# A change to a kernel

A Trainium2 kernel in Tile for eight cores. Each change is traced through the code before it is run; then its result is given, and at the end why.

## The inputs

From the reference program:

~~~python
D_MODEL = 1024
BATCH = 1
SEQ = 256
DEPTH = 2
HEAD_DIM = 64
CONV_CH = D_MODEL // 4
FOX_HEADS = (D_MODEL // 4) // HEAD_DIM
DIL_HEADS = (D_MODEL // 2) // HEAD_DIM
FOX_W = FOX_HEADS * HEAD_DIM
DIL_W = DIL_HEADS * HEAD_DIM
CONV_K = 31
DIL_CONFIGS = ((128, 1), (512, 4), (2048, 16))
BLK = 128
ROPE_THETA = 10000.0
D_FF = 2816
ALPHA = (2 * DEPTH) ** 0.25
BETA = (8 * DEPTH) ** -0.25
LN_EPS = 1e-5
FORGET_BIAS_CENTER = 3.0
IN_WIDTHS = (CONV_CH, CONV_CH, FOX_W, FOX_W, FOX_W, FOX_HEADS, DIL_W, DIL_W, DIL_W)
IN_COLS = sum(IN_WIDTHS)
SPLIT_POINTS = tuple(int(v) for v in np.cumsum(IN_WIDTHS)[:-1])
kernel_name = "hymba_style_conv_fox_dilated_deepnorm"
_drawn_inputs = setup_float32
def setup_float32(seed: int = 0) -> dict:
    key = jax.random.key(0)
    ks = jax.random.split(key, 12)
    f32 = jnp.float32
    x = jax.random.normal(ks[0], (BATCH, SEQ, D_MODEL), f32)
    w_in = jax.random.normal(ks[1], (DEPTH, D_MODEL, IN_COLS), f32) * D_MODEL ** -0.5
    w_o = jax.random.normal(ks[2], (DEPTH, D_MODEL, D_MODEL), f32) * (D_MODEL ** -0.5) * BETA
    forget_bias = FORGET_BIAS_CENTER + 0.5 * jax.random.normal(ks[3], (DEPTH, FOX_HEADS), f32)
    conv_w = jax.random.normal(ks[4], (DEPTH, CONV_K, CONV_CH), f32) * CONV_K ** -0.5
    conv_b = 0.02 * jax.random.normal(ks[5], (DEPTH, CONV_CH), f32)
    conv_ln_g = 1.0 + 0.02 * jax.random.normal(ks[6], (DEPTH, CONV_CH), f32)
    conv_ln_b = 0.02 * jax.random.normal(ks[7], (DEPTH, CONV_CH), f32)
    ffn_w_in = jax.random.normal(ks[8], (DEPTH, 2, D_MODEL, 2 * D_FF), f32) * D_MODEL ** -0.5
    ffn_w_out = jax.random.normal(ks[9], (DEPTH, 2, D_FF, D_MODEL), f32) * (D_FF ** -0.5) * BETA
    ln_g = 1.0 + 0.02 * jax.random.normal(ks[10], (DEPTH, 3, D_MODEL), f32)
    ln_b = 0.02 * jax.random.normal(ks[11], (DEPTH, 3, D_MODEL), f32)
    return {"x": x, "w_in": w_in, "w_o": w_o, "forget_bias": forget_bias,
            "conv_w": conv_w, "conv_b": conv_b, "conv_ln_g": conv_ln_g,
            "conv_ln_b": conv_ln_b, "ffn_w_in": ffn_w_in, "ffn_w_out": ffn_w_out,
            "ln_g": ln_g, "ln_b": ln_b}
def setup_float32(seed=0):
    import zlib
    import numpy as np
    out = dict(_drawn_inputs(seed))
    spreads = {}
    factors = {'conv_b': 8.0, 'conv_ln_g': 22.221, 'conv_ln_b': 22.446, 'forget_bias': 26.488}
    for name, (base, spread) in spreads.items():
        noise = np.random.default_rng([zlib.crc32(name.encode()), seed]).standard_normal(out[name].shape)
        drawn = base * np.exp(spread * noise) if base else spread * noise
        out[name] = __import__('jax').numpy.asarray(drawn.astype(out[name].dtype))
    for name, factor in factors.items():
        out[name] = (out[name] * factor).astype(out[name].dtype)
    return out
def setup_inputs():
    return {k: jnp.asarray(v).astype(jnp.bfloat16) for k, v in setup_float32(0).items()}
~~~

## The kernel

This version passes the check below.

~~~python
import math
import numpy as np
import ml_dtypes
import concourse.bass as bass
from concourse import mybir
BF = mybir.dt.bfloat16
F32 = mybir.dt.float32
ALU = mybir.AluOpType
AF = mybir.ActivationFunctionType
AX = mybir.AxisListType.X
GROUPS = [list(range(8))]
P = 128
D = 1024
C = 8
SEQ = 256
DEPTH = 2
DFF = 2816
FS = DFF // 8
MT = 3
NT = 16
ALPHA = (2 * DEPTH) ** 0.25
EPS = 1e-5
NEG = -1.0e30
GMIN = -40.0
KC = 31
def input_shard_spec():
    eight = ("core_a", "core_b", "hbm")
    return {
        "ffn_w_out": (None, None, eight, None),
        "forget_bias": (None, ("core_a", "core_b")),
    }
def _bf_consts():
    ident = np.eye(P)
    rt = np.arange(P)
    sel = (rt[:, None] % NT == np.arange(NT)[None, :]).astype(np.float64)
    ones_d = np.full((P, P), 1.0 / D)
    ones_c = np.full((P, P), 1.0 / 256)
    cols = [ident, sel, 0.5 * sel, ones_d, ones_c]
    for half in range(2):
        q = half * P + np.arange(P)[:, None]
        k = np.arange((half + 1) * P)[None, :]
        dist = q - k
        cnt = ((dist >= 0) & (dist <= 128)).astype(int)
        cnt = cnt + ((dist >= 0) & (dist % 4 == 0)) + ((dist >= 0) & (dist % 16 == 0))
        lg = np.where(cnt > 0, np.log(np.maximum(cnt, 1)), NEG)
        hi = lg.astype(ml_dtypes.bfloat16).astype(np.float64)
        lo = np.where(cnt > 0, lg - hi, 0.0)
        causal = np.where(dist >= 0, 0.0, NEG)
        cols += [hi, causal, lo]
    return np.concatenate(cols, axis=1).astype(ml_dtypes.bfloat16)
def _f32_consts():
    inv = 1.0 / (10000.0 ** (np.arange(0, 64, 2, dtype=np.float32) / 64.0))
    ang = np.arange(SEQ, dtype=np.float32)[None, :] * np.concatenate([inv, inv])[:, None].astype(np.float32)
    cos, sin = np.cos(ang), np.sin(ang)
    sin = np.concatenate([-sin[:32], sin[32:]], axis=0)
    cos2 = np.concatenate([cos / 8.0, cos], axis=0)
    sin2 = np.concatenate([sin / 8.0, sin], axis=0)
    j = np.arange(P)
    tri = np.where(j[:, None] <= j[None, :], -1.0, 0.0)
    negones = np.full((P, P), -1.0)
    return np.concatenate([cos2, sin2, tri, negones], axis=1).astype(np.float32)
def kernel(tc, ins, outs):
    nc = tc.nc
    x, out = ins["x"], outs[0]
    pid = nc.partition_id()
    bfc = _bf_consts()
    f32c = _f32_consts()
    bf_dram = nc.inline_tensor(bfc, name="bf_consts")
    f32_dram = nc.inline_tensor(f32c, name="f32_consts")
    from contextlib import ExitStack
    with ExitStack() as st:
        wp = st.enter_context(tc.sbuf_pool(name="weights", bufs=1))
        sb = st.enter_context(tc.sbuf_pool(name="work", bufs=2))
        ps_big = st.enter_context(tc.psum_pool(name="psbig", bufs=4))
        ps_part = st.enter_context(tc.psum_pool(name="pspart", bufs=2))
        ps_ln = st.enter_context(tc.psum_pool(name="psln", bufs=2))
        xs = wp.tile([P, 2, D], BF, name="xs")
        cb = wp.tile([P, bfc.shape[1]], BF, name="cb")
        nc.sync.dma_start(out=xs[:, 0, :], in_=x[0, 0:P, :])
        nc.sync.dma_start(out=cb[:], in_=bf_dram[:, :])
        nc.sync.dma_start(out=xs[:, 1, :], in_=x[0, P:2 * P, :])
        wi, wo = [], []
        def load_ffn(i, pieces):
            l, k = divmod(i, 2)
            t = wp.tile([P, C, 2, MT * P], BF, name=f"wi{i}")
            o = wp.tile([P, MT, D], BF, name=f"wo{i}")
            nc.gpsimd.memset(t[:, :, :, FS:], 0.0)
            nc.gpsimd.memset(o[96:P, 2, :], 0.0)
            src = ins["ffn_w_in"][l, k].rearrange("(c p) f -> p c f", p=P)
            step = C // pieces
            for g in range(2):
                for c0 in range(0, C, step):
                    nc.sync.dma_start(
                        out=t[:, c0:c0 + step, g, 0:FS],
                        in_=src[:, c0:c0 + step, bass.ds(pid * FS + g * DFF, FS)],
                    )
            osrc = ins["ffn_w_out"][l, k]
            nc.sync.dma_start(out=o[:, 0:2, :], in_=osrc[0:2 * P, :].rearrange("(m p) f -> p m f", p=P))
            nc.sync.dma_start(out=o[0:96, 2, :], in_=osrc[2 * P:FS, :])
            wi.append(t)
            wo.append(o)
        NV = 97
        wm, wcv, woa, woy, fbias = [], [], [], [], []
        def load_mixer(l):
            t = wp.tile([P, C, 384 + NV], BF, name=f"wm{l}")
            src = ins["w_in"][l].rearrange("(c p) f -> p c f", p=P)
            head = pid // 2
            segs = [
                (0, 1284 + pid * 64, 64),
                (64, 1796 + pid * 64, 64),
                (256, 512 + head * 64, 64),
                (320, 768 + head * 64, 64),
                (384, 2308 + pid * 64, 64),
                (448, 1024 + pid * 32, 32),
                (480, 1280 + head, 1),
            ]
            for dst, off, n in segs:
                nc.sync.dma_start(out=t[:, :, dst:dst + n], in_=src[:, :, bass.ds(off, n)])
            for b in (0, 64):
                nc.gpsimd.tensor_copy(t[:, :, 128 + b:128 + b + 32], t[:, :, b + 32:b + 64])
                nc.gpsimd.tensor_copy(t[:, :, 128 + b + 32:128 + b + 64], t[:, :, b:b + 32])
            cv = wp.tile([P, C, 512], BF, name=f"wcv{l}")
            nc.sync.dma_start(out=cv[:], in_=src[:, :, 0:512])
            a = wp.tile([P, 2, D], BF, name=f"woa{l}")
            nc.sync.dma_start(out=a[:], in_=ins["w_o"][l, 0:256, :].rearrange("(c p) f -> p c f", p=P))
            y = wp.tile([96, D], BF, name=f"woy{l}")
            nc.sync.dma_start(out=y[0:64, :], in_=ins["w_o"][l, bass.ds(512 + pid * 64, 64), :])
            nc.sync.dma_start(out=y[64:96, :], in_=ins["w_o"][l, bass.ds(256 + pid * 32, 32), :])
            fb = wp.tile([P, 1], BF, name=f"fb{l}")
            nc.sync.dma_start(out=fb[:], in_=ins["forget_bias"][l, :].partition_broadcast(P))
            wm.append(t); wcv.append(cv); woa.append(a); woy.append(y); fbias.append(fb)
        load_ffn(0, 2)
        prow = wp.tile([P, P], BF, name="prow")
        crow = wp.tile([P, P], BF, name="crow")
        nc.vector.memset(prow[:], 0.0)
        nc.vector.memset(crow[:], 0.0)
        nc.scalar.dma_start(out=prow[0:48, :], in_=ins["ln_g"].rearrange("l i (c p) -> (l i c) p", p=P))
        nc.scalar.dma_start(out=prow[48:96, :], in_=ins["ln_b"].rearrange("l i (c p) -> (l i c) p", p=P))
        for n, nm in enumerate(("conv_b", "conv_ln_g", "conv_ln_b")):
            nc.scalar.dma_start(out=prow[96 + 4 * n:100 + 4 * n, :], in_=ins[nm].rearrange("l (c p) -> (l c) p", p=P))
        nc.scalar.dma_start(out=crow[0:124, :], in_=ins["conv_w"].rearrange("l k (c p) -> (l k c) p", p=P))
        cf = wp.tile([P, f32c.shape[1]], F32, name="cf")
        nc.scalar.dma_start(out=cf[:], in_=f32_dram[:, :])
        load_mixer(0)
        load_ffn(1, 1)
        load_ffn(2, 1)
        load_mixer(1)
        load_ffn(3, 1)
        off = 0
        def cbs(n):
            nonlocal off
            v = cb[:, off:off + n]
            off += n
            return v
        ident = cbs(P)
        sel1, selh = cbs(NT), cbs(NT)
        ones_d, ones_c = cbs(P), cbs(P)
        mask_hi, mask_lo = [], []
        for half in range(2):
            w = (half + 1) * P
            mask_hi.append(cbs(2 * w).rearrange("p (h k) -> p h k", h=2))
            mask_lo.append(cbs(w))
        cos_t, sin_t = cf[:, 0:SEQ], cf[:, SEQ:2 * SEQ]
        tri2 = cf[:, 2 * SEQ:2 * SEQ + 2 * P]
        nc.scalar.preload_act_table_set("natural_log_exp_and_others")
        epst = wp.tile([P, 1], F32, name="epst")
        nc.vector.memset(epst[:], EPS)
        one1 = wp.tile([P, 1], F32, name="one1")
        nc.vector.memset(one1[:], 1.0)
        par_ps = ps_big.tile([P, 2, P], BF, name="par_ps", tag="big")
        nc.tensor.transpose(par_ps[:, 0, :], prow[:], ident)
        nc.tensor.transpose(par_ps[:, 1, :], crow[:], ident)
        par = wp.tile([P, P], F32, name="par")
        nc.vector.tensor_copy(par[:], par_ps[:, 0, :])
        cwt = wp.tile([P, DEPTH, 2, KC], BF, name="cwt")
        nc.vector.tensor_copy(
            cwt[:].rearrange("p l c k -> p l k c"),
            par_ps[:, 1, 0:124].rearrange("p (l k c) -> p l k c", l=DEPTH, c=2),
        )
        def ln_par(s):
            return par[:, s * C:(s + 1) * C], par[:, 48 + s * C:48 + (s + 1) * C]
        def bc_in(ap, n):
            return ap.unsqueeze(2).broadcast_to([P, ap.shape[1], n])
        def bc_out(ap, n):
            return ap.unsqueeze(1).broadcast_to([P, n, ap.shape[1]])
        def stats_to(v_mean, v_sq, tagp):
            mean = sb.tile([P, NT], F32, name="mean", tag=tagp + "mean")
            nc.vector.tensor_copy(mean[:], v_mean)
            var = sb.tile([P, NT], F32, name="var", tag=tagp + "var")
            nc.vector.tensor_tensor(var[:], v_mean, mean[:], op=ALU.mult)
            nc.vector.tensor_tensor(var[:], v_sq, var[:], op=ALU.subtract)
            nc.scalar.activation(var[:], var[:], AF.Ln, bias=epst[:])
            rstd = sb.tile([P, NT], F32, name="rstd", tag=tagp + "rstd")
            nc.scalar.activation(rstd[:], var[:], AF.Exp, scale=-0.5)
            return mean, rstd
        def layer_norm_half(s, h, rec, sel, hn_old, y_ps=None):
            first = y_ps is None
            if first:
                y_ps = ps_ln.tile([P, C, NT], F32, name="y_ps", tag="ln")
            for c in range(C):
                nc.tensor.matmul(
                    y_ps[:, c, :], lhsT=rec[:, c * P:(c + 1) * P], rhs=sel,
                    start=first and c == 0, stop=c == C - 1, skip_group_check=True,
                )
            y = sb.tile([P, C, NT], F32, name="y", tag="y")
            nc.vector.scalar_tensor_tensor(y[:], hn_old, ALPHA, y_ps[:], op0=ALU.mult, op1=ALU.add)
            yy = sb.tile([P, 2, C, NT], BF, name="yy", tag="yy")
            nc.scalar.activation(yy[:, 1], y[:], AF.Square)
            nc.vector.tensor_copy(yy[:, 0], y[:])
            st_ps = ps_ln.tile([P, 2, NT], F32, name="st_ps", tag="ln")
            for c in range(C):
                nc.tensor.matmul(st_ps[:], lhsT=ones_d, rhs=yy[:, :, c, :], start=c == 0, stop=c == C - 1)
            mean, rstd = stats_to(st_ps[:, 0, :], st_ps[:, 1, :], "l")
            g, b = ln_par(s)
            nc.vector.tensor_tensor(y[:], y[:], bc_out(mean[:], C), op=ALU.subtract)
            nc.vector.tensor_tensor(y[:], y[:], bc_in(g, NT), op=ALU.mult)
            nc.vector.tensor_tensor(y[:], y[:], bc_out(rstd[:], C), op=ALU.mult)
            hn = sb.tile([P, C, NT], BF, name="hn", tag=f"hn{h}")
            nc.vector.tensor_tensor(hn[:], y[:], bc_in(b, NT), op=ALU.add)
            return hn
        def all_gather(hn, h):
            hT = sb.tile([P, 10, C, NT], BF, name="hT", tag=f"hT{h}")
            nc.vector.memset(hT[:, 0:2], 0.0)
            dst = hT[:, 2:10].rearrange("p s c t -> p s (c t)")
            with tc.collective(replica_groups=GROUPS, shared_outs=[dst], sems=1, stream=f"s{h}") as cc:
                inc = cc.remote_dma_broadcast_einops(
                    dst, hn[:].rearrange("p c t -> p (c t)"), remote_sem=cc.sems[0], repeat="R p f -> S p R f")
                cc.wait_inc(cc.sems[0], inc, acquire=[dst])
            return hT
        def exchange(part, h):
            rec = sb.tile([P, D], BF, name="rec", tag=f"rec{h}")
            with tc.collective(replica_groups=GROUPS, shared_outs=[rec[:]], sems=1, stream=f"s{h}") as cc:
                inc = cc.remote_dma_broadcast_einops(
                    rec[:], part[:], remote_sem=cc.sems[0], rearrange="R (S t) f -> S (R t) f")
                cc.wait_inc(cc.sems[0], inc, acquire=[rec[:]])
            return rec
        def project_out(lhs, rhs, h):
            part = sb.tile([P, D], BF, name="part", tag=f"part{h}")
            n = len(lhs)
            for d in range(2):
                pp = ps_part.tile([P, 512], F32, name="pp", tag="part")
                for m in range(n):
                    nc.tensor.matmul(pp[:], lhsT=lhs[m], rhs=rhs[m][:, d * 512:(d + 1) * 512],
                                     start=m == 0, stop=m == n - 1)
                nc.scalar.copy(part[:, d * 512:d * 512 + 256], pp[:, 0:256])
                nc.vector.tensor_copy(part[:, d * 512 + 256:(d + 1) * 512], pp[:, 256:512])
            return part
        def sigmoid_clamped(gcl, n, tagp):
            e = sb.tile([P, n], F32, name="e", tag=tagp + "e")
            nc.scalar.activation(e[:], gcl, AF.Exp, scale=-1.0)
            nc.scalar.activation(e[:], e[:], AF.Ln, bias=one1[:])
            nc.scalar.activation(e[:], e[:], AF.Exp, scale=-1.0)
            return e
        def ffn(i, hT, h):
            gp = ps_big.tile([P, MT, P], F32, name="gp", tag="big")
            gcl = sb.tile([P, MT, P], F32, name="gcl", tag="gcl")
            sl = sb.tile([P, MT, P], F32, name="sl", tag="sl")
            for m in range(MT):
                for c in range(C):
                    nc.tensor.matmul(gp[:, m, :], lhsT=wi[i][:, c, 0, m * P:(m + 1) * P], rhs=hT[:, 2:10, c, :],
                                     start=c == 0, stop=c == C - 1)
                nc.vector.tensor_scalar_max(gcl[:, m, :], gp[:, m, :], GMIN)
                e = sigmoid_clamped(gcl[:, m, :], P, "f")
                nc.vector.tensor_tensor(sl[:, m, :], gcl[:, m, :], e[:], op=ALU.mult)
            up = ps_big.tile([P, MT, P], F32, name="up", tag="big")
            act = sb.tile([P, MT, P], BF, name="act", tag="act")
            for m in range(MT):
                for c in range(C):
                    nc.tensor.matmul(up[:, m, :], lhsT=wi[i][:, c, 1, m * P:(m + 1) * P], rhs=hT[:, 2:10, c, :],
                                     start=c == 0, stop=c == C - 1)
                nc.vector.tensor_tensor(act[:, m, :], sl[:, m, :], up[:, m, :], op=ALU.mult)
            return project_out([act[:, m, :] for m in range(MT)], [wo[i][:, m, :] for m in range(MT)], h)
        keep = {}
        def conv_path(l, hT, h):
            xw = sb.tile([P, 3, C, NT], BF, name="xw", tag="xw")
            nc.vector.tensor_copy(xw[:], hT[:, bass.ds(pid, 3)])
            cp = ps_big.tile([P, 4, 48], F32, name="cp", tag="big")
            for m in (2, 3, 0, 1):
                for c in range(C):
                    nc.tensor.matmul(cp[:, m, :], lhsT=wcv[l][:, c, m * P:(m + 1) * P], rhs=xw[:, :, c, :],
                                     start=c == 0, stop=c == C - 1)
            gcl = sb.tile([P, 96], F32, name="cgcl", tag="cgcl")
            nc.vector.tensor_scalar_max(gcl[:], cp[:, 2:4, :].rearrange("p m t -> p (m t)"), GMIN)
            sg = sigmoid_clamped(gcl[:], 96, "c")
            u = sb.tile([P, 2, 48], BF, name="u", tag="u")
            nc.vector.tensor_tensor(u[:], cp[:, 0:2, :], sg[:].rearrange("p (m t) -> p m t", m=2), op=ALU.mult)
            cy = sb.tile([P, 2, NT], F32, name="cy", tag="cy")
            prod = sb.tile([P, 2, NT, KC], BF, name="prod", tag="prod", bufs=1)
            for m in range(2):
                base = u[:, m, 2:48]
                win = bass.AP(base.tensor, base.offset, [list(base.ap[0]), [1, NT], [1, KC]])
                nc.vector.tensor_tensor(prod[:, m], win, bc_out(cwt[:, l, m, :], NT), op=ALU.mult)
            nc.vector.tensor_reduce(cy[:], prod[:], axis=AX, op=ALU.add)
            cpar = lambda k: par[:, 96 + 4 * k + 2 * l:96 + 4 * k + 2 * l + 2]
            nc.vector.tensor_tensor(cy[:], cy[:], bc_in(cpar(0), NT), op=ALU.add)
            cyy = sb.tile([P, 2, 2, NT], BF, name="cyy", tag="cyy")
            nc.scalar.activation(cyy[:, 1], cy[:], AF.Square)
            nc.vector.tensor_copy(cyy[:, 0], cy[:])
            cst = ps_ln.tile([P, 2, NT], F32, name="cst", tag="ln")
            for m in range(2):
                nc.tensor.matmul(cst[:], lhsT=ones_c, rhs=cyy[:, :, m, :], start=m == 0, stop=m == 1)
            mean, rstd = stats_to(cst[:, 0, :], cst[:, 1, :], "c")
            nc.vector.tensor_tensor(cy[:], cy[:], bc_out(mean[:], 2), op=ALU.subtract)
            nc.vector.tensor_tensor(cy[:], cy[:], bc_in(cpar(1), NT), op=ALU.mult)
            nc.vector.tensor_tensor(cy[:], cy[:], bc_out(rstd[:], 2), op=ALU.mult)
            nc.vector.tensor_tensor(cy[:], cy[:], bc_in(cpar(2), NT), op=ALU.add)
            ccl = sb.tile([P, 2, NT], F32, name="ccl", tag="ccl")
            nc.vector.tensor_scalar_max(ccl[:], cy[:], GMIN)
            sg2 = sigmoid_clamped(ccl[:].rearrange("p m t -> p (m t)"), 2 * NT, "d")
            ya = sb.tile([P, 2, NT], BF, name="ya", tag="ya")
            nc.vector.tensor_tensor(ya[:], ccl[:], sg2[:].rearrange("p (m t) -> p m t", m=2), op=ALU.mult)
            y_ps = ps_ln.tile([P, C, NT], F32, name="y_psm", tag="ln")
            for c in range(C):
                for m in range(2):
                    nc.tensor.matmul(y_ps[:, c, :], lhsT=woa[l][:, m, c * P:(c + 1) * P], rhs=ya[:, m, :],
                                     start=c == 0 and m == 0, stop=False, skip_group_check=True)
            return y_ps
        def attention(l, hT, h):
            kb = h + 1
            if h == 0:
                keep["kT"] = sb.tile([64, 2, 2 * P], BF, name="kT", tag="kT")
                keep["v"] = [sb.tile([P, 96], BF, name=f"v{i}", tag=f"v{i}") for i in range(2)]
                keep["lf"] = [sb.tile([P, P], F32, name=f"lf{i}", tag=f"lf{i}") for i in range(2)]
            kT, vt, lf = keep["kT"], keep["v"], keep["lf"]
            w = wm[l]
            tok = slice(h * P, (h + 1) * P)
            pv = ps_big.tile([P, NV], F32, name="pv", tag="big")
            hC = sb.tile([P, C, 8, NT], BF, name="hC", tag="hC")
            nc.vector.tensor_copy(hC[:].rearrange("p c s t -> p s c t"), hT[:, 2:10])
            for c in range(C):
                nc.tensor.matmul(pv[:], lhsT=hC[:, c].rearrange("p s t -> p (s t)"), rhs=w[:, c, 384:384 + NV], start=c == 0, stop=c == C - 1)
            fx = sb.tile([P, 1], F32, name="fx", tag="fx")
            fa = sb.tile([P, 1], F32, name="fa", tag="fa")
            nc.vector.tensor_tensor(fx[:], pv[:, 96:97], fbias[l][:], op=ALU.add)
            nc.vector.scalar_tensor_tensor(fa[:], fx[:], -1.0, fx[:], op0=ALU.mult, op1=ALU.min)
            nc.scalar.activation(fa[:], fa[:], AF.Exp)
            nc.scalar.activation(fa[:], fa[:], AF.Ln, bias=one1[:])
            nc.vector.tensor_scalar_min(fx[:], fx[:], 0.0)
            nc.vector.tensor_scalar(lf[h][:], fx[:].broadcast_to([P, P]), fa[:], None, op0=ALU.subtract)
            nc.scalar.copy(vt[h][:], pv[:, 0:96])
            pq = ps_big.tile([P, 3, P], F32, name="pq", tag="big")
            for m in range(3):
                for c in range(C):
                    nc.tensor.matmul(pq[:, m, :], lhsT=w[:, c, m * P:(m + 1) * P], rhs=hT[:, 2:10, c, :],
                                     start=c == 0, stop=c == C - 1)
            t1 = sb.tile([P, P], F32, name="t1", tag="t1")
            t2 = sb.tile([P, P], F32, name="t2", tag="t2")
            nc.vector.tensor_tensor(t1[:], pq[:, 0, :], cos_t[:, tok], op=ALU.mult)
            nc.vector.tensor_tensor(t2[:], pq[:, 1, :], sin_t[:, tok], op=ALU.mult)
            qT = sb.tile([64, 2, P], BF, name="qT", tag="qT")
            nc.vector.tensor_tensor(qT[:, 0, :], t1[0:64, :], t2[0:64, :], op=ALU.add)
            nc.vector.tensor_tensor(kT[:, 0, tok], t1[64:P, :], t2[64:P, :], op=ALU.add)
            nc.scalar.mul(qT[:, 1, :], pq[0:64, 2, :], 0.125)
            nc.scalar.copy(kT[:, 1, tok], pq[64:P, 2, :])
            nk = kb * P
            sp = ps_big.tile([P, 2, nk], F32, name="sp", tag="big")
            nc.tensor.matmul(sp[:], lhsT=ident, rhs=mask_hi[h], start=True, stop=False, skip_group_check=True)
            nc.tensor.matmul(sp[:, 0, :], lhsT=ident, rhs=mask_lo[h], start=False, stop=False, skip_group_check=True)
            nc.tensor.matmul(sp[:, 1, :], lhsT=lf[0][:], rhs=tri2[:, 0:nk], start=False, stop=False, skip_group_check=True)
            if h == 1:
                nc.tensor.matmul(sp[:, 1, P:2 * P], lhsT=lf[1][:], rhs=tri2[:, 0:P], start=False, stop=False, skip_group_check=True)
            for a in (1, 0):
                nc.tensor.matmul(sp[:, a, :], lhsT=qT[:, a, :], rhs=kT[:, a, 0:nk], start=False, stop=a == 0, skip_group_check=True)
            nmx = sb.tile([P, 2], F32, name="nmx", tag="nmx")
            nc.vector.tensor_reduce(nmx[:], sp[:], axis=AX, op=ALU.max, negate=True)
            pe = sb.tile([P, 2, nk], F32, name="pe", tag="pe", bufs=1)
            den = sb.tile([P, 2], F32, name="den", tag="den")
            pn = sb.tile([P, 2, nk], BF, name="pn", tag="pn")
            for a in range(2):
                nc.scalar.activation(pe[:, a, :], sp[:, a, :], AF.Exp, bias=nmx[:, a:a + 1], accum_out=den[:, a:a + 1])
                nc.vector.reciprocal(den[:, a:a + 1], den[:, a:a + 1])
                nc.vector.tensor_scalar(pn[:, a, :], pe[:, a, :], den[:, a:a + 1], None, op0=ALU.mult)
            tp = ps_big.tile([P, 2, kb, P], BF, name="tp", tag="big")
            pt = sb.tile([P, 2, kb, P], BF, name="pt", tag="pt")
            for a in range(2):
                for b in range(kb):
                    nc.tensor.transpose(tp[:, a, b, :], pn[:, a, b * P:(b + 1) * P], ident)
                nc.vector.tensor_copy(pt[:, a], tp[:, a])
            yp = ps_big.tile([96, P], F32, name="yp", tag="big")
            for a, (r0, r1) in enumerate(((0, 64), (64, 96))):
                for b in range(kb):
                    nc.tensor.matmul(yp[r0:r1, :], lhsT=vt[b][:, r0:r1], rhs=pt[:, a, b, :], start=b == 0, stop=b == kb - 1,
                                     skip_group_check=True)
            yT = sb.tile([96, P], BF, name="yT", tag="yT")
            nc.scalar.copy(yT[:], yp[:])
            return project_out([yT[:]], [woy[l][:]], h)
        hT, hn = [None, None], [None, None]
        for h in range(2):
            tp = ps_big.tile([P, C, P], BF, name="xtp", tag="big")
            for c in range(C):
                nc.tensor.transpose(tp[:, c, :], xs[:, h, c * P:(c + 1) * P], ident)
            t = sb.tile([P, 10, C, NT], BF, name="hT", tag=f"hT{h}")
            for k, eng in ((0, nc.vector.tensor_copy), (1, nc.scalar.copy)):
                eng(t[:, 2:10, 4 * k:4 * k + 4, :].rearrange("p s c t -> p c s t"),
                    tp[:, 4 * k:4 * k + 4, :].rearrange("p c (s t) -> p c s t", t=NT))
            hT[h] = t
            o = sb.tile([P, C, NT], BF, name="hn", tag=f"hn{h}")
            nc.vector.tensor_copy(o[:], t[:, bass.ds(pid + 2, 1)].rearrange("p s c t -> p (s c) t"))
            hn[h] = o
        for l in range(DEPTH):
            for s in range(3):
                cur = list(hT)
                for h in range(2):
                    y_ps = None
                    if s == 1:
                        if h == 1:
                            nc.vector.tensor_copy(cur[1][:, 0:2], cur[0][:, 8:10])
                        part = attention(l, cur[h], h)
                        y_ps = conv_path(l, cur[h], h)
                    else:
                        part = ffn(2 * l + s // 2, cur[h], h)
                    rec = exchange(part, h)
                    hn[h] = layer_norm_half(3 * l + s, h, rec, sel1 if s == 1 else selh, hn[h][:], y_ps)
                    if not (l == DEPTH - 1 and s == 2):
                        hT[h] = all_gather(hn[h], h)
        for h in range(2):
            fp = ps_big.tile([NT, C, P], BF, name="fp", tag="big")
            for c in range(C):
                nc.tensor.transpose(fp[:, c, :], hn[h][:, c, :], ident)
            fo = sb.tile([NT, D], BF, name="fo", tag=f"fo{h}")
            nc.vector.tensor_copy(fo[:, 0:512], fp[:, 0:4, :].rearrange("p c t -> p (c t)"))
            nc.scalar.copy(fo[:, 512:1024], fp[:, 4:8, :].rearrange("p c t -> p (c t)"))
            fin = sb.tile([P, D], BF, name="fin", tag=f"fin{h}")
            with tc.collective(replica_groups=GROUPS, shared_outs=[fin[:]], sems=1, stream=f"s{h}") as cc:
                inc = cc.remote_dma_broadcast_einops(fin[:], fo[:], remote_sem=cc.sems[0], repeat="R t f -> S (R t) f")
                cc.wait_inc(cc.sems[0], inc, acquire=[fin[:]])
            nc.sync.dma_start(out=out[0, h * P:(h + 1) * P, :], in_=fin[:])
~~~

## The check

Each version is built for the chip and then run in the instruction-level simulator with its race detector on. The run must end, and the outputs must be finite and agree with the reference within bounds. A version can fail by a data race, a semaphore race, a deadlock, NaN or inf, wrong values, a read of memory that it has not written, or a refusal by the build. The simulator fills memory that was never written with NaN and refuses most reads of bytes that still belong to an earlier tile. Tile gives a tile its slot at its first write; tiles of one tag take their slots in the order in which the code first writes them, while other ready work may be reordered; a deadlock over slots is found when the kernel is built. The race detector takes semaphore waits and drains, with what follows from them, as order. Queue order serves between TensorE's matmuls and transposes, except in the row-tile case below; on another engine it does not order a compute instruction's write after an earlier compute instruction's read, whatever the distance. It also counts as data races, when nothing orders them, two engines on one PSUM bank and 32-partition quadrant, reads included; two matmuls from different row tiles of one tiling mode into one bank and quadrant; and two Pool instructions in which different Q7 cores both read or both write the same 16 partitions, the cores being counted from each operand's start partition. A wait on an engine's compute instruction covers its earlier compute instructions. Most reads of SBUF or PSUM bytes last written under another tensor's name are refused, padding included.

## Change 1, to the kernel above

~~~diff
--- before.py
+++ after.py
@@ -23,6 +23,7 @@
 NEG = -1.0e30
 GMIN = -40.0
 KC = 31
+RELEASE = [2, 2, 4, 4, 4, 4, 4, 3, 4, 3, 0, 0]
 def input_shard_spec():
     eight = ("core_a", "core_b", "hbm")
     return {
@@ -71,81 +72,110 @@
     with ExitStack() as st:
         wp = st.enter_context(tc.sbuf_pool(name="weights", bufs=1))
         sb = st.enter_context(tc.sbuf_pool(name="work", bufs=2))
+        fw = st.enter_context(tc.sbuf_pool(name="ffnw", bufs=3))
         ps_big = st.enter_context(tc.psum_pool(name="psbig", bufs=4))
         ps_part = st.enter_context(tc.psum_pool(name="pspart", bufs=2))
         ps_ln = st.enter_context(tc.psum_pool(name="psln", bufs=2))
         xs = wp.tile([P, 2, D], BF, name="xs")
         cb = wp.tile([P, bfc.shape[1]], BF, name="cb")
-        nc.sync.dma_start(out=xs[:, 0, :], in_=x[0, 0:P, :])
-        nc.sync.dma_start(out=cb[:], in_=bf_dram[:, :])
-        nc.sync.dma_start(out=xs[:, 1, :], in_=x[0, P:2 * P, :])
-        wi, wo = [], []
-        def load_ffn(i, pieces):
+        cf = wp.tile([P, f32c.shape[1]], F32, name="cf")
+        prow = wp.tile([P, P], BF, name="prow")
+        crow = wp.tile([P, P], BF, name="crow")
+        nc.vector.memset(prow[:], 0.0)
+        nc.vector.memset(crow[:], 0.0)
+        SYNC = mybir.DependencyInfo(mybir.DependencyClass.Sync, mybir.DependencyReason.DATA)
+        chain = []
+        def bulk(out, in_, depth=0, after=None):
+            d = nc.sync.dma_start(out=out, in_=in_)
+            if depth and len(chain) >= depth:
+                tc.add_manual_dep(d.ins, chain[-depth].ins.name, SYNC, reason="bulk load depth")
+            if after is not None:
+                tc.add_manual_dep(d.ins, after.ins.name, SYNC, reason="bulk load gate")
+            chain.append(d)
+            return d
+        wi, wo = [None] * 4, [None] * 4
+        def ffn_pieces(i, pieces):
             l, k = divmod(i, 2)
-            t = wp.tile([P, C, 2, MT * P], BF, name=f"wi{i}")
-            o = wp.tile([P, MT, D], BF, name=f"wo{i}")
-            nc.gpsimd.memset(t[:, :, :, FS:], 0.0)
-            nc.gpsimd.memset(o[96:P, 2, :], 0.0)
+            t = fw.tile([P, C, 2, MT * P], BF, name=f"wi{i}", tag="wi")
+            o = fw.tile([P, MT, D], BF, name=f"wo{i}", tag="wo")
+            wi[i], wo[i] = t, o
+            nc.vector.memset(t[:, :, :, FS:], 0.0)
+            nc.vector.memset(o[96:P, 2, :], 0.0)
             src = ins["ffn_w_in"][l, k].rearrange("(c p) f -> p c f", p=P)
             step = C // pieces
+            res = []
             for g in range(2):
                 for c0 in range(0, C, step):
-                    nc.sync.dma_start(
-                        out=t[:, c0:c0 + step, g, 0:FS],
-                        in_=src[:, c0:c0 + step, bass.ds(pid * FS + g * DFF, FS)],
-                    )
+                    res.append((t[:, c0:c0 + step, g, 0:FS],
+                                src[:, c0:c0 + step, bass.ds(pid * FS + g * DFF, FS)]))
             osrc = ins["ffn_w_out"][l, k]
-            nc.sync.dma_start(out=o[:, 0:2, :], in_=osrc[0:2 * P, :].rearrange("(m p) f -> p m f", p=P))
-            nc.sync.dma_start(out=o[0:96, 2, :], in_=osrc[2 * P:FS, :])
-            wi.append(t)
-            wo.append(o)
+            for m in range(2):
+                res.append((o[:, m, :], osrc[m * P:(m + 1) * P, :]))
+            res.append((o[0:96, 2, :], osrc[2 * P:FS, :]))
+            return res
         NV = 97
         wm, wcv, woa, woy, fbias = [], [], [], [], []
-        def load_mixer(l):
+        def mixer_pieces(l):
             t = wp.tile([P, C, 384 + NV], BF, name=f"wm{l}")
             src = ins["w_in"][l].rearrange("(c p) f -> p c f", p=P)
             head = pid // 2
             segs = [
+                (480, 1280 + head, 1),
+                (384, 2308 + pid * 64, 64),
+                (448, 1024 + pid * 32, 32),
                 (0, 1284 + pid * 64, 64),
                 (64, 1796 + pid * 64, 64),
                 (256, 512 + head * 64, 64),
                 (320, 768 + head * 64, 64),
-                (384, 2308 + pid * 64, 64),
-                (448, 1024 + pid * 32, 32),
-                (480, 1280 + head, 1),
             ]
-            for dst, off, n in segs:
-                nc.sync.dma_start(out=t[:, :, dst:dst + n], in_=src[:, :, bass.ds(off, n)])
+            res = [(t[:, :, dst:dst + n], src[:, :, bass.ds(off, n)]) for dst, off, n in segs]
+            cv = wp.tile([P, C, 512], BF, name=f"wcv{l}")
+            for c0 in (0, 4):
+                res.append((cv[:, c0:c0 + 4], src[:, c0:c0 + 4, 0:512]))
+            y = wp.tile([96, D], BF, name=f"woy{l}")
+            res.append((y[0:64, :], ins["w_o"][l, bass.ds(512 + pid * 64, 64), :]))
+            res.append((y[64:96, :], ins["w_o"][l, bass.ds(256 + pid * 32, 32), :]))
+            a = wp.tile([P, 2, D], BF, name=f"woa{l}")
+            for c in range(2):
+                res.append((a[:, c, :], ins["w_o"][l, c * P:(c + 1) * P, :]))
+            wm.append(t); wcv.append(cv); woa.append(a); woy.append(y)
+            return res
+        def mixer_rot(l):
+            t = wm[l]
             for b in (0, 64):
-                nc.gpsimd.tensor_copy(t[:, :, 128 + b:128 + b + 32], t[:, :, b + 32:b + 64])
-                nc.gpsimd.tensor_copy(t[:, :, 128 + b + 32:128 + b + 64], t[:, :, b:b + 32])
-            cv = wp.tile([P, C, 512], BF, name=f"wcv{l}")
-            nc.sync.dma_start(out=cv[:], in_=src[:, :, 0:512])
-            a = wp.tile([P, 2, D], BF, name=f"woa{l}")
-            nc.sync.dma_start(out=a[:], in_=ins["w_o"][l, 0:256, :].rearrange("(c p) f -> p c f", p=P))
-            y = wp.tile([96, D], BF, name=f"woy{l}")
-            nc.sync.dma_start(out=y[0:64, :], in_=ins["w_o"][l, bass.ds(512 + pid * 64, 64), :])
-            nc.sync.dma_start(out=y[64:96, :], in_=ins["w_o"][l, bass.ds(256 + pid * 32, 32), :])
-            fb = wp.tile([P, 1], BF, name=f"fb{l}")
-            nc.sync.dma_start(out=fb[:], in_=ins["forget_bias"][l, :].partition_broadcast(P))
-            wm.append(t); wcv.append(cv); woa.append(a); woy.append(y); fbias.append(fb)
-        load_ffn(0, 2)
-        prow = wp.tile([P, P], BF, name="prow")
-        crow = wp.tile([P, P], BF, name="crow")
-        nc.vector.memset(prow[:], 0.0)
-        nc.vector.memset(crow[:], 0.0)
+                nc.vector.tensor_copy(t[:, :, 128 + b:128 + b + 32], t[:, :, b + 32:b + 64])
+                nc.vector.tensor_copy(t[:, :, 128 + b + 32:128 + b + 64], t[:, :, b:b + 32])
+        NB0 = P + 2 * NT
+        bulk(cb[:, 0:NB0], bf_dram[:, 0:NB0])
+        bulk(xs[:, 0, :], x[0, 0:P, :])
+        f0 = ffn_pieces(0, 2)
+        for pc in f0[0:2]:
+            bulk(*pc)
+        bulk(xs[:, 1, :], x[0, P:2 * P, :])
+        for pc in f0[2:]:
+            bulk(*pc)
         nc.scalar.dma_start(out=prow[0:48, :], in_=ins["ln_g"].rearrange("l i (c p) -> (l i c) p", p=P))
         nc.scalar.dma_start(out=prow[48:96, :], in_=ins["ln_b"].rearrange("l i (c p) -> (l i c) p", p=P))
         for n, nm in enumerate(("conv_b", "conv_ln_g", "conv_ln_b")):
             nc.scalar.dma_start(out=prow[96 + 4 * n:100 + 4 * n, :], in_=ins[nm].rearrange("l (c p) -> (l c) p", p=P))
         nc.scalar.dma_start(out=crow[0:124, :], in_=ins["conv_w"].rearrange("l k (c p) -> (l k c) p", p=P))
-        cf = wp.tile([P, f32c.shape[1]], F32, name="cf")
-        nc.scalar.dma_start(out=cf[:], in_=f32_dram[:, :])
-        load_mixer(0)
-        load_ffn(1, 1)
-        load_ffn(2, 1)
-        load_mixer(1)
-        load_ffn(3, 1)
+        bulk(cb[:, NB0:], bf_dram[:, NB0:], 2)
+        for l in range(DEPTH):
+            fb = wp.tile([P, 1], BF, name=f"fb{l}")
+            nc.scalar.dma_start(out=fb[:], in_=ins["forget_bias"][l, :].partition_broadcast(P))
+            fbias.append(fb)
+        for k, pc in enumerate(mixer_pieces(0)):
+            bulk(*pc, 2)
+            if k == 6:
+                bulk(cf[:], f32_dram[:, :], 2)
+        pending = ffn_pieces(1, 2) + ffn_pieces(2, 2)
+        later = [lambda: mixer_pieces(1), lambda: ffn_pieces(3, 2)]
+        def release(n, after):
+            for _ in range(n):
+                if not pending and later:
+                    pending.extend(later.pop(0)())
+                if pending:
+                    bulk(*pending.pop(0), 2, after)
         off = 0
         def cbs(n):
             nonlocal off
@@ -203,7 +233,8 @@
                     start=first and c == 0, stop=c == C - 1, skip_group_check=True,
                 )
             y = sb.tile([P, C, NT], F32, name="y", tag="y")
-            nc.vector.scalar_tensor_tensor(y[:], hn_old, ALPHA, y_ps[:], op0=ALU.mult, op1=ALU.add)
+            gate = nc.vector.scalar_tensor_tensor(y[:], hn_old, ALPHA, y_ps[:], op0=ALU.mult, op1=ALU.add)
+            release(RELEASE[s * 2 + h], gate)
             yy = sb.tile([P, 2, C, NT], BF, name="yy", tag="yy")
             nc.scalar.activation(yy[:, 1], y[:], AF.Square)
             nc.vector.tensor_copy(yy[:, 0], y[:])
@@ -219,20 +250,20 @@
             nc.vector.tensor_tensor(hn[:], y[:], bc_in(b, NT), op=ALU.add)
             return hn
         def all_gather(hn, h):
-            hT = sb.tile([P, 10, C, NT], BF, name="hT", tag=f"hT{h}")
-            nc.vector.memset(hT[:, 0:2], 0.0)
+            hT = hT_buf[h][turn["hT"][h] % 2]
+            turn["hT"][h] += 1
             dst = hT[:, 2:10].rearrange("p s c t -> p s (c t)")
-            with tc.collective(replica_groups=GROUPS, shared_outs=[dst], sems=1, stream=f"s{h}") as cc:
-                inc = cc.remote_dma_broadcast_einops(
-                    dst, hn[:].rearrange("p c t -> p (c t)"), remote_sem=cc.sems[0], repeat="R p f -> S p R f")
-                cc.wait_inc(cc.sems[0], inc, acquire=[dst])
+            sem = sems.pop()
+            inc = cc.remote_dma_broadcast_einops(
+                dst, hn[:].rearrange("p c t -> p (c t)"), remote_sem=sem, repeat="R p f -> S p R f")
+            cc.wait_inc(sem, inc, acquire=[dst])
             return hT
         def exchange(part, h):
-            rec = sb.tile([P, D], BF, name="rec", tag=f"rec{h}")
-            with tc.collective(replica_groups=GROUPS, shared_outs=[rec[:]], sems=1, stream=f"s{h}") as cc:
-                inc = cc.remote_dma_broadcast_einops(
-                    rec[:], part[:], remote_sem=cc.sems[0], rearrange="R (S t) f -> S (R t) f")
-                cc.wait_inc(cc.sems[0], inc, acquire=[rec[:]])
+            rec = rec_buf[h][turn["rec"][h] % 2]
+            turn["rec"][h] += 1
+            sem = sems.pop()
+            inc = cc.remote_dma_broadcast_einops(rec[:], part[:], remote_sem=sem, rearrange="R (S t) f -> S (R t) f")
+            cc.wait_inc(sem, inc, acquire=[rec[:]])
             return rec
         def project_out(lhs, rhs, h):
             part = sb.tile([P, D], BF, name="part", tag=f"part{h}")
@@ -384,12 +415,18 @@
             yT = sb.tile([96, P], BF, name="yT", tag="yT")
             nc.scalar.copy(yT[:], yp[:])
             return project_out([yT[:]], [woy[l][:]], h)
+        hT_buf = [[wp.tile([P, 10, C, NT], BF, name=f"hT{h}{k}") for k in range(2)] for h in range(2)]
+        rec_buf = [[wp.tile([P, D], BF, name=f"rec{h}{k}") for k in range(2)] for h in range(2)]
+        fin_buf = [wp.tile([P, D], BF, name=f"fin{h}") for h in range(2)]
+        turn = {"hT": [0, 0], "rec": [0, 0]}
+        for k in range(2):
+            nc.vector.memset(hT_buf[0][k][:, 0:2], 0.0)
         hT, hn = [None, None], [None, None]
         for h in range(2):
             tp = ps_big.tile([P, C, P], BF, name="xtp", tag="big")
             for c in range(C):
                 nc.tensor.transpose(tp[:, c, :], xs[:, h, c * P:(c + 1) * P], ident)
-            t = sb.tile([P, 10, C, NT], BF, name="hT", tag=f"hT{h}")
+            t = wp.tile([P, 10, C, NT], BF, name=f"hTx{h}")
             for k, eng in ((0, nc.vector.tensor_copy), (1, nc.scalar.copy)):
                 eng(t[:, 2:10, 4 * k:4 * k + 4, :].rearrange("p s c t -> p c s t"),
                     tp[:, 4 * k:4 * k + 4, :].rearrange("p c (s t) -> p c s t", t=NT))
@@ -397,31 +434,36 @@
             o = sb.tile([P, C, NT], BF, name="hn", tag=f"hn{h}")
             nc.vector.tensor_copy(o[:], t[:, bass.ds(pid + 2, 1)].rearrange("p s c t -> p (s c) t"))
             hn[h] = o
-        for l in range(DEPTH):
-            for s in range(3):
-                cur = list(hT)
-                for h in range(2):
-                    y_ps = None
-                    if s == 1:
-                        if h == 1:
-                            nc.vector.tensor_copy(cur[1][:, 0:2], cur[0][:, 8:10])
-                        part = attention(l, cur[h], h)
-                        y_ps = conv_path(l, cur[h], h)
-                    else:
-                        part = ffn(2 * l + s // 2, cur[h], h)
-                    rec = exchange(part, h)
-                    hn[h] = layer_norm_half(3 * l + s, h, rec, sel1 if s == 1 else selh, hn[h][:], y_ps)
-                    if not (l == DEPTH - 1 and s == 2):
-                        hT[h] = all_gather(hn[h], h)
-        for h in range(2):
-            fp = ps_big.tile([NT, C, P], BF, name="fp", tag="big")
-            for c in range(C):
-                nc.tensor.transpose(fp[:, c, :], hn[h][:, c, :], ident)
-            fo = sb.tile([NT, D], BF, name="fo", tag=f"fo{h}")
-            nc.vector.tensor_copy(fo[:, 0:512], fp[:, 0:4, :].rearrange("p c t -> p (c t)"))
-            nc.scalar.copy(fo[:, 512:1024], fp[:, 4:8, :].rearrange("p c t -> p (c t)"))
-            fin = sb.tile([P, D], BF, name="fin", tag=f"fin{h}")
-            with tc.collective(replica_groups=GROUPS, shared_outs=[fin[:]], sems=1, stream=f"s{h}") as cc:
-                inc = cc.remote_dma_broadcast_einops(fin[:], fo[:], remote_sem=cc.sems[0], repeat="R t f -> S (R t) f")
-                cc.wait_inc(cc.sems[0], inc, acquire=[fin[:]])
-            nc.sync.dma_start(out=out[0, h * P:(h + 1) * P, :], in_=fin[:])
+        shared = [t[:] for grp in (hT_buf, rec_buf) for pair in grp for t in pair] + [t[:] for t in fin_buf]
+        NSEM = 26
+        with tc.collective(replica_groups=GROUPS, shared_outs=shared, sems=NSEM) as cc:
+            sems = list(cc.sems)[::-1]
+            for l in range(DEPTH):
+                for s in range(3):
+                    cur = list(hT)
+                    for h in range(2):
+                        y_ps = None
+                        if s == 1:
+                            if h == 0:
+                                mixer_rot(l)
+                            else:
+                                nc.vector.tensor_copy(cur[1][:, 0:2], cur[0][:, 8:10])
+                            part = attention(l, cur[h], h)
+                            y_ps = conv_path(l, cur[h], h)
+                        else:
+                            part = ffn(2 * l + s // 2, cur[h], h)
+                        rec = exchange(part, h)
+                        hn[h] = layer_norm_half(3 * l + s, h, rec, sel1 if s == 1 else selh, hn[h][:], y_ps)
+                        if not (l == DEPTH - 1 and s == 2):
+                            hT[h] = all_gather(hn[h], h)
+            for h in range(2):
+                fp = ps_big.tile([NT, C, P], BF, name="fp", tag="big")
+                for c in range(C):
+                    nc.tensor.transpose(fp[:, c, :], hn[h][:, c, :], ident)
+                fo = sb.tile([NT, D], BF, name="fo", tag=f"fo{h}")
+                nc.vector.tensor_copy(fo[:, 0:512], fp[:, 0:4, :].rearrange("p c t -> p (c t)"))
+                nc.scalar.copy(fo[:, 512:1024], fp[:, 4:8, :].rearrange("p c t -> p (c t)"))
+                sem = sems.pop()
+                inc = cc.remote_dma_broadcast_einops(fin_buf[h][:], fo[:], remote_sem=sem, repeat="R t f -> S (R t) f")
+                cc.wait_inc(sem, inc, acquire=[fin_buf[h][:]])
+                nc.sync.dma_start(out=out[0, h * P:(h + 1) * P, :], in_=fin_buf[h][:])
~~~

### Trace

1. Hunks in order.
 - `RELEASE`: twelve counts, indexed by sublayer and half.
 - Pools: `fw` (bufs=3) holds `wi`/`wo` under shared tags. `cf`, `prow` and `crow` are allocated earlier.
 - `bulk`: sync-queue DMA with manual Sync edges to `chain[-depth]` and to a gate.
 - `ffn_pieces`/`mixer_pieces`: return piece lists. The memsets move from Pool to Vector, and `mixer_rot` moves to Vector at its use.
 - Load order: `cb` is split at `NB0`, `cf` is issued after mixer piece 6, and `fb` goes on the ACT queue.
 - `layer_norm_half`: keeps `gate` and calls `release`.
 - `all_gather`/`exchange`: alternating fixed buffers, one semaphore per use from a single collective, with no per-call block.
 - `hTx{h}` are new initial tiles. `hT_buf`, `rec_buf` and `fin_buf` are in `wp`. One collective with `NSEM = 26` surrounds the main loops.

2. Do the split pieces cover every byte read? `NB0 = P + 2*NT` = 160, which is `ident` 128 + `sel1` 16 + `selh` 16. `cb[:, NB0:]` takes the remaining 1408 of 1568 columns. In `wi`, the DMAs write columns 0:352 of each g and c in steps of 4, and `t[:, :, :, FS:]` writes 352:384. In `wo`, m=0 and m=1 are full, m=2 has partitions 0:96 by DMA and 96:128 by memset. `wm` has 0:128, 256:384, 384:448, 448:480 and 480 by DMA, while `mixer_rot` writes 128:256. `wcv` is c 0:4 and 4:8; `woa` is c=0,1; `woy` is 0:64 and 64:96. No byte is left as NaN.

3. Are all pieces issued in the trace before their readers? `ffn_pieces(i, 2)` gives 4 + 2 + 1 = 7. `mixer_pieces` gives 7 + 2 + 2 + 2 = 13. The total to release is 14 + 13 + 7 = 34, and `RELEASE` sums to 34. The argument `s` in `layer_norm_half` is already `3 * l + s`, so the index runs 0..11.
 - ffn 1 is read at sublayer 2, after indices 0..3: 12 issued, 7 needed.
 - ffn 2 is read at sublayer 3, after index 5: 20 issued, 14 needed.
 - Mixer 1 is read at sublayer 4, after index 7: 27 issued, 27 needed. `wm[1]` exists from the 15th release, inside index 4.
 - ffn 3 is read at sublayer 5, after index 9: 34 issued, 34 needed.
 The two tight cases are exact, so neither reads an unissued piece.

4. Could the gates form a cycle? The gate of index g needs `rec`, hence `part`, hence weights of sublayer at most g/2. By step 3 those pieces were released at indices below g. The depth edge names `chain[-2]`, always an earlier DMA. Taking the first argument as the waiting instruction, every edge points backwards in trace order, and a blocked sync queue holds only later-needed loads. The final output DMAs follow all of them.

5. Slots of `fw`. wi0, wi1 and wi2 take three slots, and wi3's first write is its memset, traced in release number 28 at index 8 (sublayer 4, half 0). It waits for wi0's readers, the matmuls of `ffn(0, ...)` in sublayer 0, both halves long traced. `wo` goes the same way. wi3 is then fully rewritten per step 2, so no bytes of the earlier tile are read.

6. Space. The weight sets fall from 4 × 18432 = 73728 to 3 × 18432 = 55296 bytes. `hT` (4 × 2560) and `rec` (4 × 2048) keep their sizes but change pool; `fin` falls from four copies to two; `hTx` adds 5120. The total falls compared with a version that fitted.

7. Semaphores: 12 exchanges + 10 gathers + 2 final broadcasts = 24 pops of 26. Each is used by one transfer and one wait, so no wait can be met by another round's increments. Two remain unused; no printed line forbids that.

8. Can a peer overwrite `rec_buf[h][k]` while it is still read? Core B reads `rec` of round n in the y matmuls, which feed `y`, `hn` and B's gather n. Core A sends exchange n+1 only from a `part` computed from gather n, which contains B's piece. So B's read precedes even round n+1, while the buffer is rewritten at round n+2. The last round has no later writer.

9. The same for `hT_buf`. Turns: sublayer 0 → buf 0, 1 → buf 1, 2 → buf 0, 3 → buf 1, 4 → buf 0. Gather n+2 of A needs B's part n+2, which needs B's own hn n+1. That follows B's matmuls on hT n, all of which feed `part`. Is `conv_path` covered, since `exchange` needs only `part`? Its `xw` copy feeds `y_ps`, which is an input of `hn` n+1, so it is also before.

10. One reader lies off that chain: `nc.vector.tensor_copy(cur[1][:, 0:2], cur[0][:, 8:10])` reads half 0's buffer during half 1. At l=0 it reads buf 0 (turn 0), and turn 2 rewrites buf 0 in sublayer 2 half 0. Does anything put the copy before B's part of sublayer 2 half 0? That part is finished by Vector copies in `project_out`, traced later on the same engine, and a wait on an engine's compute instruction covers its earlier compute instructions. The copy needs only gather 0 of half 0, as columns 0:2 of `cur[1]` have no remote writer, so it is ready before half 0's next sublayer can exist. It would have to be postponed by a whole sublayer to slip. At l=1 it reads buf 1 (turn 3), which no turn 5 rewrites.

11. Unwritten slots 0:2. `hT_buf[0][0]` and `hT_buf[0][1]` get the memset, and the gathers write only 2:10, so the zeros last. For half 1 the copy of step 10 writes 0:2 before `conv_path` reads `bass.ds(pid, 3)`. At l=0 that is buf 0, at l=1 buf 1, each filled by its own copy. `hTx` is read at 2:10 and at pid+2, between 2 and 9; its 0:2 is never read.

12. Reuse of `part`, `hn` and `fo` as DMA sources. These remain rotating tiles, and a source is rewritten two rounds later. By then the core has waited on a later receive that needs every peer's earlier receive, including this core's contribution, so the source read is complete.

13. The default stream replaces s0 and s1. If sends and waits share one queue, the order is send, wait, next send, the same on all eight cores. Each wait needs sends that stand ahead of it on every core, so it cannot close a circle. How the collective block treats compute inside it is not in the printed lines, and the Trainium skill does not say.

14. Vector neighbours. The moved copies and memsets have one SBUF input or none, so none has two inputs in different quadrants, the hang case of the skill's VectorE page. The memset at partition 96 covers 32 partitions. The rotation reads columns 0:128 and writes 128:256, disjoint. No PSUM tag or bank changes, and the arithmetic is unchanged.

15. Weighing. No certain fault was found. The riskiest new access is the remote rewrite of `hT_buf[0][0]` at turn 2 against the halo copy; it is closed by the later Vector copies in `project_out`, whose result every peer must receive before sending that gather. What remains is the builder's treatment of one long collective with two spare semaphores. The forecast is a pass.

Verdict before the run: it passes the check (chance of passing: 77 in 100).

### Result

The version passed the check.

## Why change 1 passed

A near version read memory that it had not written, or went out of bounds:

~~~text
concourse.bass_interp.WorkerFailure: Worker process crashed during simulation: 1 (exit code 1), 2 (exit code 1), 3 (exit code 1), 4 (exit code 1), 6 (exit code 1), 7 (exit code 1), 8 (exit code 1)
Worker 1 raised RuntimeError: Attempt to read data for sbuf tensor woy1_1061 (id: 146) accessed memory that's partially uninitialized
(The other workers' errors are in this exception's `raised`, and on stderr.)
~~~

From that version to this one:

~~~diff
--- before.py
+++ after.py
@@ -24,5 +24,5 @@
 GMIN = -40.0
 KC = 31
-RELEASE = [2, 2, 4, 4, 3, 3, 3, 3, 6, 6, 0, 0]
+RELEASE = [2, 2, 4, 4, 4, 4, 4, 3, 4, 3, 0, 0]
 def input_shard_spec():
     eight = ("core_a", "core_b", "hbm")
~~~

The change replaces loads issued up front (`load_mixer(1)`, `load_ffn(3, 1)`) with pieces issued by `release(RELEASE[s * 2 + h], gate)`, so each reader is correct only if its pieces come earlier in the trace. `layer_norm_half` runs after that half's `attention` or `ffn`, so its releases come too late for that half. The queue holds 14 FFN pieces, 13 mixer pieces and then 7 of FFN 3.

With `RELEASE = [2, 2, 4, 4, 4, 4, 4, 3, 4, 3, 0, 0]`, the first eight entries sum to 27. That is all 14 + 13 pieces before `attention(1, ...)`; the first ten sum to 34, all of FFN 3.

The near version's first eight entries, 2+2+4+4+3+3+3+3, sum to 24. Mixer pieces 1 to 10 are then issued; the tenth is `y[0:64, :]`. The eleventh, `y[64:96, :]`, and both `woa` pieces are missing when `project_out([yT[:]], [woy[l][:]], h)` reads all 96 partitions. The message names `woy1_1061` as "partially uninitialized", which fits exactly. The rule, that memory never written holds NaN and that a read of it can be refused, comes from the check's description and the message.

On a chip. No chip run of this version is shown, and a pass in the simulator leaves that open.

The trace in hindsight. The forecast was right, and step 3 decided it: its sums 12, 20, 27 and 34 against needs of 7, 14, 27 and 34 recount correctly, and it marked the two exact cases. Step 12 is false in one item: it lists "`part`, `hn` and `fo`" and says "a source is rewritten two rounds later", but each `fo` tag is written once and never rewritten. Step 13 rested on a guess, "If sends and waits share one queue"; `cc.wait_inc` by default executes nothing and holds later accesses of the acquired buffers. Step 4 guessed the argument order of the manual dependency, and step 10 the scheduler's placement of the halo copy. The result settles the doubt about one long collective with 24 of 26 semaphores used, for this check only.

To carry over. When up-front weight loads become pieces released during the computation, sum the releases that precede each reader in the trace and compare with the pieces queued up to and including the last one it reads. Releases made after the reader in the same half do not count.
